# A change to a kernel

A Trainium2 kernel in raw Bass. Each change is traced through the code before it is run; then its result is given, and at the end why.

## The inputs

From the reference program:

~~~python
D_MODEL = 1024
BATCH = 1
SEQ = 256
DEPTH = 2
HEAD_DIM = 64
MIX_WIDTH = D_MODEL
N_HEADS_A = (MIX_WIDTH // 2) // (2 * HEAD_DIM)
DV_A = 2 * HEAD_DIM
N_HEADS_B = (MIX_WIDTH // 2) // HEAD_DIM
DILATED_PATTERNS = ((128, 1), (512, 4), (2048, 16))
N_HEADS_C = (MIX_WIDTH // 2) // HEAD_DIM
MOBA_BLOCK = 256
MOBA_TOPK = 3
MOBA_Q_CHUNK = 16
N_HEADS_D = (MIX_WIDTH // 2) // HEAD_DIM
FORGET_BIAS_INIT = 4.0
Q_BLOCK = 128
NUM_BUCKETS = 32
MAX_DISTANCE = 128
N_BIAS_HEADS = max(N_HEADS_A + N_HEADS_B, N_HEADS_C)
D_FF = -(-8 * D_MODEL // (3 * 256)) * 256
LN_EPS = 1e-5
DEEPNORM_ALPHA = (2 * DEPTH) ** 0.25
DEEPNORM_BETA = (8 * DEPTH) ** -0.25
ATTN_SCALE = HEAD_DIM ** -0.5
AB_SIZES = [N_HEADS_A * 2 * HEAD_DIM, N_HEADS_A * 2 * HEAD_DIM, N_HEADS_A * DV_A,
            N_HEADS_B * HEAD_DIM, N_HEADS_B * HEAD_DIM, N_HEADS_B * HEAD_DIM]
CD_SIZES = [N_HEADS_C * HEAD_DIM] * 3 + [N_HEADS_D * HEAD_DIM] * 3 + [N_HEADS_D]
IN_AB = sum(AB_SIZES)
NA_KH = 8
def setup_inputs(seed=0):
    out = dict(first_inputs(seed))
    for name, value in second_inputs(seed + 1).items():
        if name != "x":
            out[name + "_2"] = value
    return out
def setup_inputs(seed=0):
    import zlib
    import numpy as np
    out = dict(_drawn_inputs(seed))
    spreads = {}
    factors = {'b_ada': 3.955,
     'diff_subln_g': 8.0,
     'forget_b': 32.056,
     'b_ada_2': 2.797,
     'norm_g_2': 8.0,
     'qk_norm_g_2': 8.0,
     'na_rpb_2': 8.0,
     'wa_sink_2': 8.0}
    for name, (base, spread) in spreads.items():
        noise = np.random.default_rng([zlib.crc32(name.encode()), seed]).standard_normal(out[name].shape)
        drawn = base * np.exp(spread * noise) if base else spread * noise
        out[name] = jnp.asarray(drawn.astype(out[name].dtype))
    for name, factor in factors.items():
        out[name] = (out[name] * factor).astype(out[name].dtype)
    return out
~~~

## The kernel

This version passes the check below. Parts that the changes do not touch are left out, as marked.

~~~python
from contextlib import ExitStack
import numpy as np
import concourse.bass as bass
from concourse import mybir
F32 = mybir.dt.float32
F32R = mybir.dt.float32r
ALU = mybir.AluOpType
ACT = mybir.ActivationFunctionType
AX = mybir.AxisListType
P = 128
D = 1024
NT = D // P
T = 256
# ... lines 14 to 20 left out
SPLIT = 4
# ... lines 22 to 24 left out
SCALE = HD ** -0.5
LAMBDA_INIT = 0.8 - 0.6
NA_H = 8
RPB_H, RPB_W = 15, 31
NEG = -1e30
BIAS_L = 384
# ... lines 31 to 34 left out
NA_ROWS, NA_WIDTH = 7, 128
# ... lines 36 to 86 left out
class Tally:
    def __init__(self, sem, credit=0):
        self.sem, self.total, self.credit = sem, credit, credit
    def take(self, n):
        at = self.total
        self.total += n
        return at
# ... lines 94 to 104 left out
def each(eng, lo, hi, unroll, body, chain=None, links=0):
    for s in range(lo, hi):
        body(At(None, s, 1, 1))
class Chain:
    def __init__(self, eng, sem):
        self.eng, self.sem, self.k, self.reg, self.per = eng, sem, 0, None, 0
# ... lines 111 to 115 left out
    def mark(self, ins):
        self.k += 1
        ins.then_inc(self.sem, 1)
        return self.k
    def wait(self, k):
        self.eng.wait_ge(self.sem, self.reg * self.per + k if self.reg is not None else k)
    def link(self, ins):
        self.wait(self.mark(ins))
class Chunk:
    def __init__(self, n, kind, weight, k0, kt, c0, cw, order):
        self.n, self.kind, self.weight = n, kind, weight
# ... lines 127 to 131 left out
class Stage:
    def __init__(self, kind, *, ada=None, bias=None, bias_in=None, chunks=None, diff=None,
                 first=None, gain=None, gain_b=None, gate=None, groups=None, h_wait=None, half=None, hidden=None,
                 hi=None, host=None, items=None, koff=None, ktile=None, last_ln=None, layer=None, hosted=None,
                 mm=None, n=None, name=None, nblk=None, need=None, normed=None, o_wait=None, out=None, pairs=None,
                 q_in=None, qoff=None, qtile=None, ready=None, rmm=None, ro=None, root=None, rows=None, sums=None, scale=None,
                 shift=None, silu=None, sink=None, sq=None, steps=None, take=None, unroll=None, vblk=None,
                 vcol=None, vrow=None, vw=None, what=None, x=None, x_out=None, a32=None, halves=None, sub=None):
        self.kind, self.ada, self.bias, self.bias_in = kind, ada, bias, bias_in
        self.chunks, self.diff, self.first, self.gain, self.gain_b = chunks, diff, first, gain, gain_b
        self.gate, self.groups, self.h_wait, self.half, self.hidden = gate, groups, h_wait, half, hidden
        self.hi, self.host, self.items, self.koff, self.ktile = hi, host, items, koff, ktile
        self.last_ln, self.layer, self.hosted, self.mm, self.n = last_ln, layer, hosted, mm, n
        self.name, self.nblk, self.need, self.normed, self.o_wait, self.out = name, nblk, need, normed, o_wait, out
        self.pairs, self.q_in, self.qoff, self.qtile, self.ready = pairs, q_in, qoff, qtile, ready
        self.rmm, self.ro, self.root, self.rows, self.sums, self.scale = rmm, ro, root, rows, sums, scale
        self.shift, self.silu, self.sink, self.sq, self.steps = shift, silu, sink, sq, steps
        self.take, self.unroll, self.vblk, self.vcol, self.vrow = take, unroll, vblk, vcol, vrow
# ... lines 150 to 164 left out
        self.bias, self.sink, self.diff, self.out = bias, sink, diff, out
# ... lines 166 to 174 left out
def _build(nc, ctx, a, c, out):
    def sem(name):
        return ctx.enter_context(nc.semaphore(name))
    def sb(name, shape, dt=F32):
        return ctx.enter_context(nc.sbuf_tensor(name, shape, dt))
    X = sb("X", [P, NT, 2 * T])
    HH = sb("H_hi", [P, NT, 2 * T], F32R)
    HL = sb("H_lo", [P, NT, 2 * T], F32R)
# ... lines 183 to 185 left out
    T1 = sb("tmp1", [P, 2, 2 * T])
    T2 = sb("tmp2", [P, 2, 2 * T])
    RB = sb("rstd", [P, 2 * T])
# ... lines 189 to 196 left out
    G_COLS = sb("gain_cols", [P, 112])
    E_COLS = sb("head_gain_cols", [P, 9])
    AD = [sb("ada0", [P, 48, 1]), sb("ada1", [P, 48, 1]), sb("ada2", [P, 72, 2]), sb("ada3", [P, 72, 2])]
    GS = sb("gain_scale", [P, NT, 2])
# ... lines 201 to 208 left out
    MX = sb("min_part", [P, 4])
    NM = sb("neg_max", [P, 4])
# ... lines 211 to 230 left out
    BT = region("bias", [P, 4096])
# ... lines 232 to 241 left out
    XIN = region("x_rows", [P, 2, D])
    CIN = region("ctx_rows", [P, 2, D])
# ... lines 244 to 247 left out
    T5ROW = region("t5_rows", [N_T5, BIAS_L])
    RPB = region("rpb_rows", [NA_H, 2, NA_ROWS, NA_WIDTH])
    LROW = region("lambda_rows", [P, 4, HD])
    LPROD = region("lambda_prod", [P, 2, HD])
    FRAW = region("forget_raw", [P, KC, 8])
# ... lines 253 to 258 stand in the diff
    FD_MIN = PR[0:8, 1, 0:T]
    FD_ONE = PT[0:8, 0, 0:2, :]
    CUM = [BT[r:r + 8, 8 * T:9 * T] for r in (0, HD)]
    NCUM = [BT[r:r + 8, 9 * T:10 * T] for r in (0, HD)]
    CUMS = [BT[r:r + 8, 8 * T:10 * T] for r in (0, HD)]
    NEGSEL = [BT[r:r + 8, 10 * T:10 * T + 8 * P].rearrange("h (a p) -> h a p", a=8) for r in (0, HD)]
    BANK = [ctx.enter_context(nc.psum_tensor(f"bank{b}", [P, 512], F32)) for b in range(8)]
# ... lines 266 to 268 left out
    t5_dram = nc.dram_tensor("t5_skew", (T5_COPIES, N_T5, BIAS_L), F32, kind="Internal").ap()
    na_lines = nc.dram_tensor("na_lines", (2 * NA_H, NA_ROWS * NA_WIDTH), F32, kind="Internal").ap()
    na_dram = nc.dram_tensor("na_skew", (64, NA_LINE), F32, kind="Internal").ap()
# ... lines 272 to 274 left out
    piece_used = Tally(sem("piece_used"), SPLIT)
    ada_used, ada_sum, ada_out = sem("ada_used"), sem("ada_sum"), sem("ada_out")
    ev_act, ev_dve = Tally(sem("evac_act"), 2), Tally(sem("evac_dve"), 2)
    const_in, rows_in, setup_mm = sem("const_in"), sem("rows_in"), sem("setup_mm")
    tokens_in = sem("tokens_in")
    TURN_BANKS = (3, 4, 5, 6, 1, 0, 3, 4)
    setup_act, t5_rows, region_free = sem("x_turned"), sem("t5_rows_ready"), sem("lambda_done")
    skew_out, skew_src, na_out = sem("skew_out"), sem("skew_src"), sem("na_out")
# ... lines 283 to 289 stand in the diff
    silu_g, act32, act_hi = Tally(sem("silu_g")), Tally(sem("act32"), 1), Tally(sem("act_hi"))
    act_ready = Tally(sem("act_ready"), 1)
    bias_in = Tally(sem("bias_in"))
    fg_x, fg_abs, fg_exp = sem("forget_logit"), sem("forget_abs"), sem("forget_exp")
    fg_cum, fg_sel = sem("forget_cum"), sem("forget_select")
    fg_in, fg_hi, fg_lo, fg_mm = sem("forget_in"), sem("forget_hi_done"), sem("forget_lo_done"), sem("forget_logits")
    qn_sq, qn_sums, qn_root = Tally(sem("qknorm_sq")), Tally(sem("qknorm_sums")), Tally(sem("qknorm_root"))
    qn_rstd, qn_mm, qn_read = Tally(sem("qknorm_rstd")), Tally(sem("qknorm_mm")), Tally(sem("qknorm_read"), 2)
    spread_in = sem("spread_in")
    scores, nmax = Tally(sem("scores")), Tally(sem("neg_max_ready"))
    exp_done, sink_done = Tally(sem("exp_done"), 4), Tally(sem("sink_exp_done"))
    scaled, probs = Tally(sem("row_scale_ready")), Tally(sem("probs_ready"))
    second = Tally(sem("second_map_scaled"))
    turned, copied = Tally(sem("probs_turned")), Tally(sem("turned_copied"), 2)
    pv_done, o_done = Tally(sem("pv_done")), Tally(sem("o_done"), 2)
# ... lines 305 to 311 stand in the diff
    counts = {"a": 0}
    def view(w):
        return w.rearrange("(t p) n -> p t n", p=P)
    def chunk(kind, w, k0, kt, c0, cw=CW, order=None):
        ch = Chunk(len(CHUNKS), kind, w, k0, kt, c0, cw, order)
# ... lines 317 to 326 left out
    def group(engine):
        tally = ev_act if engine == "act" else ev_dve
        g = Group(n=len(GROUPS), tally=tally, done=tally.take(1) + 1)
# ... lines 330 to 334 left out
        m, at = ch.order
# ... lines 336 to 363 left out
        kind = it.what[0]
        return [12] if kind == "kv" else [(0 if kind == "q" else 8) + it.what[1] + j for j in range(2)] \
            if kind in "qk" else []
    def add(kind, **k):
        now = dict(h_wait=h_ready.total, o_wait=o_done.total, x=x_ready.total,
                   bias_in=bias_in.total, last_ln=False)
        PLAN.append(Stage(kind, **{**now, **k}))
        return PLAN[-1]
    def ada_run(n):
        add("ada", chunks=[ada_chunk() for _ in range(n)], hosted=len(ADA))
# ... lines 374 to 377 left out
    def mod(kind, ada, shift, scale, n, gain=None, gain_b=None, last_ln=False):
        s = add(kind, ada=ada, shift=shift, scale=scale, n=n, gain=gain, gain_b=gain_b, last_ln=last_ln,
                need=None if last_ln else need(ada, max(shift, scale)))
        if kind != "mod":
            s.x = x_ready.total
            s.stat_in, s.stat = stat_in.take(8), stat_mm.take(8)
            s.rstd = rstd_sq.take(1)
            if kind == "ln":
                s.mean, s.cen = mean_mm.take(1), centred.take(8)
        if kind == "ln":
# ... lines 388 to 394 stand in the diff
            g = chunk("g", view(w_in), 0, KC, CW * s)
            a1 = ada_chunk() if host and len(ADA) < sum(ADA_CHUNKS) else None
            u = chunk("g", view(w_in), 0, KC, DFF + CW * s)
            steps.append(Step(g=g, u=u, host=a1, gg=group("act"), ug=group("dve")))
        done = len(ADA) if steps[-1].host is None and host else None
        add("ffn_in", hosted=done, n=n, steps=steps, silu=silu_g.take(11), a32=act32.take(11), hi=act_hi.take(11),
            ready=act_ready.take(11), host=host)
# ... lines 402 to 406 left out
        add("proj", n=n, groups=groups, ada=ada, gate=gate, half=half, hidden=True, first=first,
            ready=act_ready.total, x_out=x_ready.take(1),
            need=need(ada, gate))
    def w_out(w, n, ada, gate, first, hosted):
# ... lines 411 to 413 left out
        add("proj", hosted=all_hosted, n=n, groups=groups, ada=ada, gate=gate, half=False, hidden=False, first=first,
            ready=o_done.total, x_out=x_ready.take(1),
            need=need(ada, gate))
    def qkv(w, items, n, hosted, q_n, layer):
        st = add("qkv", n=n, items=[], ready=h_ready.total, first=n == T, layer=layer)
# ... lines 419 to 426 left out
        st.done = ev_act.total
        if layer >= 2:
            st.sq, st.sums, st.root, st.rstd = qn_sq.take(13), qn_sums.take(13), qn_root.take(4), qn_rstd.take(4)
            st.rows = {t: q_n if t < 8 else n for t in range(13)}
            st.mm, st.take = {}, {}
            for at in sorted(QK_AT):
                for what in QK_AT[at]:
                    if what[0] in ("spread", "rope", "dup"):
                        st.mm[what], st.take[what] = qn_mm.take(1), qn_read.take(1)
            st.bias_in = bias_in.total + 16 * 34
        st.hosted = len(ADA)
        state.update(q_in=st.done, normed=None, hosted=st.hosted)
    def heads(qtile, ktile, vcol, out, bias, sink=None, diff=False, nblk=lambda qt: 4, qoff=0, koff=0, vblk=0,
              vrow=640, vw=P):
        return [Half(n=0, p=p, qt=qt, nb=nblk(qt), q=qtile(p), k=ktile(p), qoff=qoff, koff=koff, vblk=vblk,
                     vcol=vcol(p), vw=vw, vrow=vrow, bias=bias and (lambda hh, p=p, qt=qt: bias(p, hh, qt)),
                     sink=None if sink is None else sink(p), diff=diff, out=out(p))
                for p in range(4) for qt in range(2)]
    def attention(halves, sub=None):
        s = add("attn", halves=halves, sub=sub, **state)
        s.bias_in = bias_in.total
        for n, h in enumerate(halves):
            h.n = n
            h.u, h.ex = scores.take(2), exp_done.take(2)
            h.mx, h.sc = nmax.take(2), scaled.take(1)
            h.sk = sink_done.take(2) if h.sink is not None else None
            h.pb = probs.take(h.units)
# ... lines 454 to 460 left out
        at = 0
# ... lines 462 to 464 left out
    def causal_heads(q, k, vcol, out_tile, bias, diff=False):
        return heads(lambda p: q + p, lambda p: k + p, lambda p: vcol + P * p, lambda p: out_tile + p, bias,
                     diff=diff, nblk=lambda qt: qt + 1, vrow=D)
    def t5(h0):
        def bias(p, hh, qt):
# ... lines 470 to 531 left out
    def split_low(eng, at, f):
# ... lines 533 to 535 left out
        eng.tensor_tensor(WL[:, p.g % SPLIT, 0:p.kt * CW].rearrange("p (t n) -> p t n", n=CW),
                          raw_ap(ch.n, ch.kt, CW)[:, p.k0:p.k0 + p.kt, :],
                          WH[:, p.g % SPLIT, 0:p.kt * CW].rearrange("p (t n) -> p t n", n=CW).bitcast(F32),
                          ALU.subtract).then_inc(lo_done[p.g % 2], 1)
# ... lines 540 to 550 left out
        before = lambda s: CHUNKS[f(s).n - RAW]
# ... lines 552 to 562 left out
    act_waited, pool_waited, sp_waited = sem("act_waited"), sem("pool_waited"), sem("sp_waited")
    def wait_apart(eng, on, value, count):
        eng.wait_ge(on, value)
        eng.sem_inc(count, 1)
    block = ctx.enter_context(nc.Block())
    @block.sync
    def _(sp):
        def load(at, f):
            ch = f(at.u)
            wait_slot(sp, at, f)
            src = ch.weight[:, ch.k0:ch.k0 + ch.kt, bass.ds(at(lambda s: f(s).c0), ch.cw)]
            sp.dma_start(raw_ap(ch.n, ch.kt, ch.cw), src).then_inc(landed[ch.n % RAW], 16)
# ... lines 575 to 586 left out
        def bias(s, part, parts):
            if part == 0:
                sp.wait_ge(skew_out, 48)
                sp.wait_ge(region_free, 1)
                sp.wait_ge(h_ready.sem, s.h_wait)
                if s.what == "na":
                    sp.wait_ge(na_out, 16)
            if s.what == "t5":
                h0, n = s.rows
                tiles = [(CAUSAL[:, :], c["neg_causal"])]
                for r in range(0, P, T5_COPIES):
                    src = bass.AP(t5_dram.tensor, h0 * BIAS_L + P - 1 - r,
                                  [[N_T5 * BIAS_L - 1, T5_COPIES], [BIAS_L, n], [1, T]])
                    tiles.append((BT[r:r + T5_COPIES, 0:n * T].rearrange("p (h k) -> p h k", h=n), src))
            else:
                tiles, row = [], NA_ROWS * NA_WIDTH
                for q in range(4):
                    half, qt = q % 2, q // 2
                    for h in range(NA_H):
                        src = bass.AP(na_dram.tensor, (s.layer * NA_H + h) * row + (3 - q) * NA_WIDTH + 63,
                                      [[NA_LINE - 1, 64], [NA_WIDTH, 4], [1, 64]])
                        dst = BT[64 * half:64 * half + 64, 512 * h + T * qt:512 * h + T * qt + T]
                        tiles.append((dst.rearrange("p (i k) -> p i k", i=4), src))
                if part == 0:
                    for dst, src in ((SPREAD, c["head_spread"]), (COS[:, :], c["cos"]), (SIN[:, :], c["sin"]),
                                     (dup[0][:, :], c["dup0"]), (dup[1][:, :], c["dup1"])):
                        sp.dma_start(dst, src).then_inc(spread_in, 16)
                tiles += [(NEIGH[:, :], c["neg_neighbour"]), (WINDOW[:, :, :].rearrange("p q k -> p (q k)"), c["neg_window"])]
            for dst, src in tiles[len(tiles) * part // parts:len(tiles) * (part + 1) // parts]:
                sp.dma_start(dst, src).then_inc(bias_in.sem, 16)
        for s, after in zip(PLAN, PLAN[1:] + [None]):
# ... lines 618 to 620 left out
            elif s.kind == "qkv":
                for it in s.items:
# ... lines 623 to 625 left out
                    if 2 <= s.items.index(it) < 2 + parts:
                        bias(after, s.items.index(it) - 2, parts)
                    if it.host:
                        load_one(it.host)
            elif s.kind == "ffn_in":
                ffn_in(s)
            elif s.kind == "proj":
# ... lines 633 to 641 left out
    def _(pool):
        chain = Chain(pool, pool_chain)
        def const(dst, src):
            pool.dma_start(dst, src).then_inc(const_in, 16)
        def setup():
            for t in credited:
# ... lines 648 to 658 left out
            chain.link(pool.memset(RPB[:, :, :, :], 0.0))
            for l in range(2):
                pool.dma_start(RPB[:, l, :, 48:48 + RPB_W],
                               a["na_rpb_2"][l, :, 4:4 + NA_ROWS, :]).then_inc(skew_src, 16)
            pool.wait_ge(skew_src, 32)
            for l in range(2):
                src = RPB[:, l, :, :].rearrange("h i w -> h (i w)")
                pool.dma_start(na_lines[l * NA_H:(l + 1) * NA_H, :], src).then_inc(skew_out, 16)
            pool.dma_start(FRAW[:, :, :], view(a["w_in_cd"][0])[:, :, 3 * D:3 * D + 8]).then_inc(fg_in, 16)
# ... lines 668 to 683 stand in the diff
                pool.wait_ge(act_hi.sem, at(lambda k: s.hi + k + 1))
                pool.tensor_tensor(AL[:, bass.ds(t, 2), 0:s.n], T2[:, :, 0:s.n],
                                   AH[:, bass.ds(t, 2), 0:s.n].bitcast(F32), ALU.subtract
                                   ).then_inc(act_ready.sem, 1)
            each(pool, 0, 10, unroll(s), step)
            step(At(None, 10, 1, 1))
# ... lines 690 to 700 stand in the diff
                pool.dma_start(CUMS[1], CUMS[0]).then_inc(fg_sel, 16)
            elif s.kind == "attn":
                if s.sub:
                    pool.wait_ge(skew_out, 48)
                    pool.dma_start(na_dram, na_lines.rearrange("h w -> (h w)").rearrange("(o n) -> o n", o=1)
                                   .broadcast_to([64, NA_LINE])).then_inc(na_out, 16)
    @block.tensor
    def _(pe):
# ... lines 709 to 737 left out
        def features(at, f, grp, kt_all, k_base, xh, xl, n, width=2, left=None, ready=None, hook=None):
            ch = f(at.u)
            for i, pc in enumerate(ch.pieces):
# ... lines 741 to 753 left out
                ins.then_inc(piece_used.sem, 1)
# ... lines 755 to 767 left out
        def modulated(last):
            return lambda kk: pe.wait_ge(h_ready.sem, last - NT + kk + 1)
        def qk_norm(s, i, j):
            for what in QK_AT.get((i, j), ()):
# ... lines 772 to 780 left out
                elif kind in ("spread", "rope", "dup"):
                    pe.wait_ge(qn_read.sem, s.take[what] - 1)
# ... lines 783 to 789 left out
                    elif kind == "rope":
                        pe.wait_ge(qn_read.sem, s.take["spread", t] + 1)
                        ins = mm(o[:, 0:T], rotate[:, :], qk_tile(t)[:, 0:T], True, True)
                    else:
                        pe.wait_ge(qn_read.sem, s.take["rope", 12] + 1)
# ... lines 795 to 822 left out
        def ffn_in(s):
# ... lines 824 to 830 left out
            step(At(None, 0, 1, 1), modulated(s.h_wait))
# ... lines 832 to 834 left out
        def proj(s, norm):
# ... lines 836 to 838 left out
            def hidden(kk):
                if kk % 2 == 0:
                    pe.wait_ge(act_ready.sem, s.ready - NF // 2 + kk // 2 + 1)
# ... lines 842 to 856 left out
        def setup():
# ... lines 858 to 867 left out
            for i, b in enumerate(TURN_BANKS):
                src, k = (XIN, CIN)[i // 4], i % 4
# ... lines 870 to 876 left out
        def sums(s, m, done=None):
            for t in (2 * m, 2 * m + 1):
                if s.kind == "ln":
                    if done:
                        pe.wait_ge(ev_dve.sem, done)
# ... lines 882 to 886 left out
        def squares(s, t, bank):
            pe.wait_ge(stat_in.sem, s.stat_in + t + 1)
            mm(bank[:, 0:s.n], ones[:, :], T1[:, t % 2, 0:s.n], t == 0, t == NT - 1).then_inc(stat_mm.sem, 1)
# ... lines 890 to 903 left out
        def attn(s):
# ... lines 905 to 954 left out
            def sub_sums():
                for j in range(2):
                    pe.wait_ge(sub_sq, j + 1)
                    pe.wait_ge(copied.sem, s.sub_cp + j - 1)
                    mm(B_T[(s.sub_cp + j) % 2][:, :], ones[:, :], T1[:, j, :], True, True).then_inc(sub_mm, 1)
            pe.wait_ge(ev_act.sem, s.q_in)
# ... lines 961 to 982 left out
        for before, s, after in zip([None] + PLAN, PLAN, PLAN[1:] + [None]):
# ... lines 984 to 1002 left out
    def _(act):
        chain = Chain(act, act_chain)
        late = list(range(SPLIT))
        one = At(None, 0, 1, 1)
        def split(at, f):
# ... lines 1008 to 1010 left out
            act.wait_ge(piece_used.sem, at(lambda s: f(s).g + 1))
# ... lines 1012 to 1017 left out
        def used(at, f):
            act.wait_ge(piece_used.sem, at(lambda s: f(s).g + SPLIT + 1))
        def rows(dst, src):
            act.dma_start(dst, src).then_inc(rows_in, 16)
        def setup():
# ... lines 1023 to 1036 left out
            for dst, src in ((XIN, a["x"]), (CIN, a["ctx_2"])):
                act.dma_start(dst[:, :, :], src.rearrange("a (q p) d -> p (a q) d", p=P)).then_inc(tokens_in, 16)
# ... lines 1039 to 1044 left out
            for i, b in enumerate(TURN_BANKS):
                act.wait_ge(setup_mm, 3 + i)
                half = (i // 4) * T
                act.activation(X[:, 2 * (i % 4):2 * (i % 4) + 2, half:half + T],
# ... lines 1049 to 1053 left out
        def square(s, t):
            act.wait_ge(stat_mm.sem, s.stat + t - 1)
            act.activation(T1[:, t % 2, 0:s.n], X[:, t, 0:s.n], ACT.Square).then_inc(stat_in.sem, 1)
        def squares(s, m, done):
            if s.kind == "rms":
                act.wait_ge(ev_dve.sem, done)
                for t in (2 * m, 2 * m + 1):
                    square(s, t)
        def stats(s, before):
            act.wait_ge(x_ready.sem, s.x)
            for t in range(6 if s.kind == "rms" and before.kind == "proj" else 0, NT):
                if s.kind == "ln":
                    act.wait_ge(centred.sem, s.cen + t + 1)
                square(s, t)
            act.wait_ge(stat_mm.sem, s.stat + NT)
            bank, eps = (B_T[0], EPS[:, 0:1]) if s.kind == "ln" else (B_STAT, EPS[:, 1:2])
            act.activation(RB[:, 0:s.n], bank[:, 0:s.n], ACT.Sqrt, bias=eps, scale=1.0 / D).then_inc(rstd_sq.sem, 1)
# ... lines 1071 to 1090 stand in the diff
                (r, k), w = place(t), s.rows[t]
                if r:
                    act.wait_ge(qn_sums.sem, s.sums + ROUND_END[r - 1])
                act.activation(SQUARES[k][:, 0:w], pair[j][:, 0:w], ACT.Square).then_inc(qn_sq.sem, 1)
        def qk_roots(s, i, j):
            for kind, r in QK_AT.get((i, j), ()):
                if kind == "sums":
                    rows = slice(0, 32 * len(ROUNDS[r]))
# ... lines 1099 to 1101 left out
                    act.activation(RB[rows, :], B_STAT[rows, :], ACT.Sqrt, bias=EPS[rows, 1:2], scale=1.0 / HD
                                   ).then_inc(qn_root.sem, 1)
        def qkv(s):
            if s.layer == 0:
                act.wait_ge(skew_out, 48)
            for i, it in enumerate(s.items):
# ... lines 1108 to 1116 left out
                if kind in "qk":
                    dst, t = (QB if kind == "q" else KB), it.what[1]
                    for j in range(2):
                        ins = act.activation(dst[:, t + j, 0:n], pair[j][:, 0:n], ACT.Copy,
                                             scale=-SCALE if s.first and kind == "q" else 1.0)
                elif kind == "v":
# ... lines 1123 to 1134 left out
                ins.then_inc(ev_act.sem, 1)
        def ffn_in(s):
            n = s.n
            def hidden_hi(at):
                t = at(lambda k: 2 * k)
                wait_apart(act, act32.sem, at(lambda k: s.a32 + k + 1), act_waited)
                act.activation(AH[:, bass.ds(t, 2), 0:n], T2[:, :, 0:n], ACT.Copy).then_inc(act_hi.sem, 1)
            def step(at):
# ... lines 1143 to 1146 left out
                act.wait_ge(act32.sem, at(lambda k: s.a32 + k))
                act.activation(T1[:, 0, 0:n], PAIR[gg.n % 2][0][:, 0:n], ACT.Silu)
                act.activation(T1[:, 1, 0:n], PAIR[gg.n % 2][1][:, 0:n], ACT.Silu).then_inc(silu_g.sem, 1)
                act.wait_ge(silu_g.sem, at(lambda k: s.silu + k + 1))
                act.sem_inc(ev_act.sem, 1)
# ... lines 1152 to 1163 left out
        def forget_logs():
            act.wait_ge(fg_mm, 1)
            act.activation(FD, B_STAT[0:8, 0:T], ACT.Identity, bias=FB[:, 0:1]).then_inc(fg_x, 1)
            act.wait_ge(fg_abs, 1)
            chain.link(act.activation(FD_ABS, FD_ABS, ACT.Exp, scale=-1.0))
            act.activation(FD_ABS, FD_ABS, ACT.Ln, bias=1.0).then_inc(fg_exp, 1)
        def attn(s):
            hs = s.halves
            def exp(h):
# ... lines 1173 to 1179 left out
                for hh in range(2) if h.sink is not None else ():
                    act.activation(ES[:, first + hh:first + hh + 1], SINK[:, h.sink + hh:h.sink + hh + 1], ACT.Exp,
                                   bias=NM[:, first + hh:first + hh + 1]).then_inc(sink_done.sem, 1)
# ... lines 1183 to 1203 left out
            def sub_roots():
                for j in range(2):
                    act.wait_ge(sub_mm, j + 1)
                    ins = act.activation(T2[:, j, :], B_T[(s.sub_cp + j) % 2][:, :], ACT.Sqrt, bias=EPS[:, 0:1],
                                         scale=1.0 / P)
# ... lines 1209 to 1220 left out
        for before, s, after in zip([None] + PLAN, PLAN, PLAN[1:] + [None]):
# ... lines 1222 to 1243 left out
    def _(dve):
        chain = Chain(dve, dve_chain)
# ... lines 1246 to 1254 left out
        def used(at, f):
            dve.wait_ge(piece_used.sem, at(lambda s: f(s).g + SPLIT + 1))
        def ada(at, f, part=0, parts=1):
# ... lines 1258 to 1266 left out
            for k in range(AK * part // parts, AK * (part + 1) // parts):
                for v in range(nv):
# ... lines 1269 to 1272 left out
                    else:
                        chain.wait(closed["acc"][v])
# ... lines 1275 to 1277 left out
            if part == parts - 1:
                chain.wait(closed["acc"][nv - 1])
                dve.sem_inc(ada_used, 1)
        def ahead_of(at, f, host=None, hook=None):
# ... lines 1282 to 1292 left out
        def columns(g):
            m, at = ADA[AG * g].order
            nv, n = vectors(ADA[AG * g]), AW // P
            bias = (B1 if m < 2 else B2)[:, m % 2, :]
            dve.wait_ge(ada_sum, g + 1)
            b = bias[:, n * at:n * at + n]
            col = ACC[:, g % 2, 0, 0:n * nv]
            chain.link(dve.tensor_reduce(col, B_ADA[:, 0:P * nv].rearrange("p (c i) -> p c i", i=32), AX.X, ALU.add,
# ... lines 1301 to 1306 left out
            dve.scalar_tensor_tensor(out=o, in0=i, scalar=1.0 / 32, in1=b, op0=ALU.mult, op1=ALU.add
                                     ).then_inc(ada_out, 1)
        def setup():
# ... lines 1310 to 1318 left out
            dve.tensor_copy(G_COLS[:, :], b0[:, 264:376])
            chain.link(dve.tensor_copy(E_COLS[:, :], b0[:, 376:385]))
            dve.sem_inc(cols_done, 1)
            for j in (1, 2, 4, 5):
                dve.tensor_scalar(B1[:, :, 8 * j:8 * j + 8], B1[:, :, 8 * j:8 * j + 8], 1.0, None, ALU.add)
            for j in (1, 4, 7):
                dve.tensor_scalar(B2[:, :, 8 * j:8 * j + 8], B2[:, :, 8 * j:8 * j + 8], 1.0, None, ALU.add)
            dve.tensor_scalar(E_COLS[:, 0:1], E_COLS[:, 0:1], 1.0 - LAMBDA_INIT, None, ALU.mult)
            for k in (1, 3, 5, 7):
                ins = dve.tensor_scalar(E_COLS[:, k:k + 1], E_COLS[:, k:k + 1], -SCALE, None, ALU.mult)
            dve.wait_ge(const_in, 16 * 9)
            ins = dve.tensor_scalar(NSINK[:, :], SINK[:, :], -1.0, None, ALU.mult)
            chain.link(ins)
            dve.wait_ge(silu_done, 1)
        def lambdas():
            dve.wait_ge(setup_mm, 2)
            dve.scalar_tensor_tensor(out=T5ROW[:, :], in0=BANK[2][0:N_T5, 0:BIAS_L], scalar=-1.0, in1=T5MASK[:, :],
                                     op0=ALU.mult, op1=ALU.add).then_inc(t5_rows, 1)
            pairs = LROW[:, :, :].rearrange("p (a b) d -> p a b d", b=2)
            chain.link(dve.tensor_tensor(LPROD[:, :, :], pairs[:, :, 0, :], pairs[:, :, 1, :], ALU.mult))
            dve.tensor_reduce(LAM[:, 0:2], LPROD[:, :, :], AX.X, ALU.add).then_inc(lam_sum, 1)
            dve.wait_ge(lam_exp, 1)
            ins = dve.scalar_tensor_tensor(out=LAM[:, 4:5], in0=LAM[:, 3:4], scalar=LAMBDA_INIT, in1=LAM[:, 2:3],
                                           op0=ALU.subtract, op1=ALU.subtract)
            chain.link(ins)
            dve.wait_ge(fg_hi, 1)
            dve.tensor_tensor(FL[:, :, :], FRAW[:, :, :], FH[:, :, :].bitcast(F32), ALU.subtract).then_inc(fg_lo, 1)
# ... lines 1346 to 1353 stand in the diff
            if rms:
# ... lines 1355 to 1360 stand in the diff
                    dve.scalar_tensor_tensor(out=X[:, t, 0:n], in0=B_STAT[:, 0:n], scalar=-1.0 / D, in1=X[:, t, 0:n],
                                             op0=ALU.mult, op1=ALU.add).then_inc(centred.sem, 1)
                dve.wait_ge(centred.sem, s.cen + NT)
# ... lines 1364 to 1396 stand in the diff
            n = s.n
            def step(at):
                ahead_of(at, lambda k: s.steps[k].g, (lambda k: s.steps[k].host) if s.steps[at.u].host else None)
                ahead_of(at, lambda k: s.steps[k].u)
                used(at, lambda k: s.steps[k].u.pieces[-1])
                dve.wait_ge(silu_g.sem, at(lambda k: s.silu + k + 1))
                dve.wait_ge(act_ready.sem, at(lambda k: s.ready + k))
                pair = PAIR[s.steps[at.u].ug.n % 2]
                for j in range(2):
                    ins = dve.tensor_tensor(T2[:, j, 0:n], T1[:, j, 0:n], pair[j][:, 0:n], ALU.mult)
                ins.then_inc(act32.sem, 1)
                dve.wait_ge(act32.sem, at(lambda k: s.a32 + k + 1))
                dve.sem_inc(ev_dve.sem, 1)
            each(dve, 0, 11, 2, step)
            if s.hosted:
                close(s.hosted)
        def proj(s):
            n, ad = s.n, AD[s.ada]
            dve.wait_ge(ada_out, s.need)
            for m, g in enumerate(s.groups):
# ... lines 1417 to 1420 left out
                if m == 0 and s.half:
                    chain.link(dve.tensor_scalar(GS[:, :, 0:n // T], ad[:, 8 * s.gate:8 * s.gate + 8, 0:n // T], 0.5,
                                                 None, ALU.mult))
                if s.first:
                    for j in range(2):
                        t = 2 * m + j
                        ins = dve.tensor_scalar(T2[:, j, 0:n], pair[j][:, 0:n], ad[:, 8 * s.gate + t, :], None, ALU.mult)
                    chain.link(ins)
                    ins = dve.scalar_tensor_tensor(out=X[:, 2 * m:2 * m + 2, 0:n], in0=X[:, 2 * m:2 * m + 2, 0:n],
                                                   scalar=ALPHA, in1=T2[:, :, 0:n], op0=ALU.mult, op1=ALU.add)
                else:
                    for j in range(2):
                        t = 2 * m + j
                        for v in range(n // T):
                            cols = slice(v * T, v * T + T)
                            gate = GS[:, t, v:v + 1] if s.half else ad[:, 8 * s.gate + t, v:v + 1]
                            ins = dve.scalar_tensor_tensor(out=X[:, t, cols], in0=pair[j][:, cols], scalar=gate,
                                                           in1=X[:, t, cols], op0=ALU.mult, op1=ALU.add)
                chain.link(ins)
# ... lines 1440 to 1443 left out
        def sub_norm():
            dve.wait_ge(sub_rt, 1)
            for j in range(2):
                o, r = OF[:, 2 * j:2 * j + 2, :], T2[:, j, :].rearrange("p (t n) -> p t n", t=2)
                chain.link(dve.reciprocal(r, r))
                chain.link(dve.scalar_tensor_tensor(out=o, in0=o, scalar=E_COLS[:, 0:1], in1=r, op0=ALU.mult,
                                                    op1=ALU.mult))
                chain.link(dve.tensor_copy(HH[:, 2 * j:2 * j + 2, 0:T], o))
                chain.link(dve.tensor_tensor(HL[:, 2 * j:2 * j + 2, 0:T], o,
                                             HH[:, 2 * j:2 * j + 2, 0:T].bitcast(F32), ALU.subtract))
        def forget_cum():
# ... lines 1455 to 1460 left out
            chain.link(dve.drain())
# ... lines 1462 to 1465 left out
            dve.tensor_scalar(NCUM[0], CUM[0], -1.0, None, ALU.mult).then_inc(fg_cum, 1)
        def qk_norm(s, i, j):
            for what in QK_AT.get((i, j), ()):
                kind, t = what
                if kind == "recip":
                    rows = slice(0, 32 * len(ROUNDS[t]))
                    dve.wait_ge(qn_root.sem, s.root + t + 1)
                    dve.reciprocal(RB[rows, :], RB[rows, :]).then_inc(qn_rstd.sem, 1)
# ... lines 1474 to 1495 left out
        def attn(s):
            dve.wait_ge(bias_in.sem, s.bias_in)
            hs = s.halves
            def maxima(h):
# ... lines 1500 to 1502 left out
                for hh in range(2) if free else ():
                    j = first + hh
                    dve.wait_ge(scores.sem, h.u + hh + 1)
                    o, src = (MX if h.bias else NM)[:, j:j + 1], BANK[j][:, free]
# ... lines 1507 to 1516 left out
                for hh in range(2) if h.bias else ():
                    j, w = first + hh, min(nk, T)
                    if free:
                        chain.wait(marks[hh])
# ... lines 1521 to 1542 left out
            def join(h):
                first, nk = 2 * (h.n % 2), P * h.nb
                dve.wait_ge(second.sem, h.second + 1)
                dve.scalar_tensor_tensor(out=PR[:, first, 0:nk], in0=PR[:, first, 0:nk], scalar=RI[:, first:first + 1],
                                         in1=PR[:, first + 1, 0:nk], op0=ALU.mult, op1=ALU.add).then_inc(probs.sem, 1)
            def take(h, pair):
                o = B_O[pair % 2][:, 0:T]
                dve.wait_ge(pv_done.sem, h.pv + 1)
                if h.diff:
                    dve.tensor_copy(OF[:, h.out, :], o).then_inc(o_done.sem, 1)
                else:
                    hi, lo = HH[:, h.out, h.qoff:h.qoff + T], HL[:, h.out, h.qoff:h.qoff + T]
                    chain.link(dve.tensor_copy(hi, o))
                    dve.tensor_tensor(lo, o, hi.bitcast(F32), ALU.subtract).then_inc(o_done.sem, 1)
# ... lines 1557 to 1622 left out
~~~

## The check

Each version is built for the chip and then run in the instruction-level simulator with its race detector on. The run must end, and the outputs must be finite and agree with the reference within bounds. A version can fail by a data race, a semaphore race, a deadlock, NaN or inf, wrong values, a read of memory that it has not written, or a refusal by the build. The simulator fills memory that was never written with NaN and refuses most reads of bytes that still belong to an earlier tile.

## Change 1, to the kernel above

~~~diff
--- before.py
+++ after.py
@@ -253,6 +253,8 @@
     assert used["at"] <= nc.sbuf_usable_end
     OUTR = XIN
     SPREAD = PR[:, 0, 0:P]
+    NORM_TILE = [T1[:, 0, :], T1[:, 1, :], T2[:, 0, :], T2[:, 1, :]]
+    NORM_HALF, FULL_HALF = ([t[:, k % 2, T * (k // 2):T * (k // 2) + T] for k in range(4)] for t in (T1, T2))
     SQUARES = [T1[:, 0, :], T1[:, 1, :], T2[:, 0, :], T2[:, 1, :]]
     FD = PR[0:8, 0, 0:T]
     FD_ABS = PR[0:8, 0, T:2 * T]
@@ -283,7 +285,7 @@
     silu_done, cols_done = sem("silu_done"), sem("cols_done")
     lam_sum, lam_exp = sem("lambda_sums"), sem("lambda_exp")
     h_ready = Tally(sem("h_ready"), 2)
-    mod_src, mod_hi, mod_t2 = Tally(sem("mod_src")), Tally(sem("mod_hi")), Tally(sem("mod_t2"), 2)
+    mod_src, mod_hi, x_norm = Tally(sem("mod_src")), Tally(sem("mod_hi")), Tally(sem("x_normed"))
     centred = Tally(sem("centred"))
     stat_in, stat_mm = Tally(sem("stat_in")), Tally(sem("stat_mm"), 2)
     rstd_sq, mean_mm, x_ready = Tally(sem("rstd_sqrt")), Tally(sem("mean_mm")), Tally(sem("x_ready"))
@@ -305,7 +307,7 @@
     sub_sq, sub_mm, sub_rt = sem("sub_sq"), sem("sub_mm"), sem("sub_root")
     dve_chain, act_chain, pool_chain = sem("dve_chain"), sem("act_chain"), sem("pool_chain")
     out_mm, out_cp, out_dma = sem("out_mm"), sem("out_cp"), sem("out_dma")
-    credited = [piece_used, ev_act, ev_dve, h_ready, mod_t2, act32, stat_mm, act_ready,
+    credited = [piece_used, ev_act, ev_dve, h_ready, act32, stat_mm, act_ready,
                  exp_done, copied, o_done, qn_read]
     CHUNKS, PIECES, GROUPS, ADA = [], [], [], []
     W = {"ada": [a["w_ada"][0], a["w_ada"][1], a["w_ada_2"][0], a["w_ada_2"][1]]}
@@ -388,7 +390,8 @@
             s.x_out = x_ready.take(1)
         if not last_ln:
             s.src = mod_src.take(8) if kind != "mod" else None
-            s.hi, s.t2, s.h = (t.take(8) for t in (mod_hi, mod_t2, h_ready))
+            s.hi, s.h = mod_hi.take(8), h_ready.take(8)
+            s.xn = x_norm.take(8) if kind == "ln" else None
     def ffn(w_in, w_out, n, ada, gate, half, hosted, first):
         steps, host = [], hosted
         for s in range(NF // 2):
@@ -668,16 +671,6 @@
             pool.wait_ge(t5_rows, 1)
             pool.dma_start(t5_dram.rearrange("r n l -> n r l"),
                            T5ROW[:, None, :].broadcast_to([N_T5, T5_COPIES, BIAS_L])).then_inc(skew_out, 16)
-        def low(s):
-            def tile(at):
-                par = at.u % 2
-                t = at(lambda k: k)
-                pool.wait_ge(mod_hi.sem, at(lambda k: s.hi + k + 1))
-                pool.wait_ge(mod_t2.sem, at(lambda k: s.t2 + k + 1))
-                pool.tensor_tensor(HL[:, bass.ds(t, 1), 0:s.n], T2[:, par:par + 1, 0:s.n],
-                                   HH[:, bass.ds(t, 1), 0:s.n].bitcast(F32), ALU.subtract
-                                   ).then_inc(h_ready.sem, 1)
-            each(pool, 0, 8, 2, tile)
         def ffn_in(s):
             def step(at):
                 t = at(lambda k: 2 * k)
@@ -690,11 +683,10 @@
         for s in PLAN:
             if s.kind == "setup":
                 setup()
-            elif s.kind in ("mod", "ln", "rms") and not s.last_ln:
-                low(s)
             elif s.kind == "ffn_in":
                 ffn_in(s)
             elif s.kind == "qkv" and s.layer == 1:
+                pool.wait_ge(h_ready.sem, s.h_wait)
                 for sel in NEGSEL:
                     pool.dma_start(sel, c["neg_select"].rearrange("h (a p) -> h a p", a=8)).then_inc(fg_sel, 16)
                 pool.wait_ge(fg_cum, 2)
@@ -1071,20 +1063,27 @@
         def modulate(s):
             act.wait_ge(ada_out, s.need)
             ad = AD[s.ada]
-            def tile(at):
-                par, t = at.u % 2, at(lambda k: k)
+            for t in range(NT):
+                src = NORM_TILE[t % 4] if s.kind == "rms" else NORM_HALF[t % 4]
                 if s.kind != "mod":
-                    act.wait_ge(mod_src.sem, at(lambda k: s.src + k + 1))
-                wait_apart(act, h_ready.sem, at(lambda k: s.h + k - 1), act_waited)
+                    act.wait_ge(mod_src.sem, s.src + t + 1)
                 for v in range(s.n // T):
-                    cols = slice(v * T, v * T + T)
-                    src = T1[:, par, cols] if s.kind == "rms" else \
-                        X[:, bass.ds(t, 1), cols].rearrange("p o n -> p (o n)")
-                    sc = GS[:, bass.ds(t, 1), v] if s.kind == "rms" else ad[:, bass.ds(at(lambda k: 8 * s.scale + k), 1), v]
-                    sh = ad[:, bass.ds(at(lambda k: 8 * s.shift + k), 1), v]
-                    ins = act.activation(T2[:, par, cols], src, ACT.Identity, bias=sh, scale=sc)
-                ins.then_inc(mod_t2.sem, 1)
-            each(act, 0, 8, 2, tile)
+                    cols, sh = slice(v * T, v * T + T), ad[:, 8 * s.shift + t, v:v + 1]
+                    if s.kind == "rms":
+                        ins = act.activation(HH[:, t, cols], src[:, cols], ACT.Identity, bias=sh)
+                    elif s.kind == "ln":
+                        ins = act.activation(HH[:, t, cols], src[:, cols], ACT.Identity, bias=GS[:, t, 1:2],
+                                             scale=GS[:, t, 0:1])
+                    else:
+                        ins = act.activation(HH[:, t, cols], X[:, t, cols], ACT.Identity, bias=sh,
+                                             scale=ad[:, 8 * s.scale + t, v:v + 1])
+                ins.then_inc(mod_hi.sem, 1)
+                if s.kind == "ln":
+                    act.activation(X[:, t, 0:T], src[:, 0:T], ACT.Identity,
+                                   bias=G_COLS[:, s.gain_b + t:s.gain_b + t + 1],
+                                   scale=G_COLS[:, s.gain + t:s.gain + t + 1]).then_inc(x_norm.sem, 1)
+            if s.kind == "ln":
+                act.wait_ge(x_norm.sem, s.xn + NT)
         def qk_squares(s, it):
             pair = PAIR[it.grp.n % 2]
             for j, t in enumerate(item_tiles(it)):
@@ -1346,8 +1345,6 @@
             dve.wait_ge(fg_lo, 1)
             dve.sem_inc(region_free, 1)
             dve.wait_ge(setup_act, 8)
-        def flat(ap):
-            return ap.rearrange("p o n -> p (o n)")
         def norm(s):
             n, ad = s.n, AD[s.ada]
             rms = s.kind == "rms"
@@ -1355,6 +1352,12 @@
                 nv = n // T
                 g = G_COLS[:, s.gain:s.gain + 8][:, :, None].broadcast_to([P, 8, nv])
                 chain.link(dve.tensor_tensor(GS[:, :, 0:nv], ad[:, 8 * s.scale:8 * s.scale + 8, 0:nv], g, ALU.mult))
+            if s.kind == "ln" and not s.last_ln:
+                g, b = G_COLS[:, s.gain:s.gain + 8], G_COLS[:, s.gain_b:s.gain_b + 8]
+                sc, sh = (ad[:, 8 * k:8 * k + 8, 0] for k in (s.scale, s.shift))
+                dve.tensor_tensor(GS[:, :, 0], sc, g, ALU.mult)
+                chain.link(dve.tensor_tensor(GS[:, :, 1], sc, b, ALU.mult))
+                chain.link(dve.tensor_tensor(GS[:, :, 1], GS[:, :, 1], sh, ALU.add))
             if s.kind == "ln":
                 dve.wait_ge(mean_mm.sem, s.mean + 1)
                 for t in range(NT):
@@ -1364,33 +1367,55 @@
             if s.kind != "mod":
                 dve.wait_ge(rstd_sq.sem, s.rstd + 1)
                 chain.link(dve.reciprocal(RB[:, 0:n], RB[:, 0:n]))
-            linked = s.kind == "ln"
-            def tile(at):
-                par, t = at.u % 2, at(lambda k: k)
-                x = flat(X[:, bass.ds(t, 1), 0:n])
-                if s.kind != "mod":
+            def scaled_tile(t):
+                if rms:
+                    if t >= 4:
+                        dve.wait_ge(h_ready.sem, s.h + t - 3)
+                    for v in range(n // T):
+                        cols = slice(v * T, v * T + T)
+                        ins = dve.scalar_tensor_tensor(out=NORM_TILE[t % 4][:, cols], in0=X[:, t, cols],
+                                                       scalar=GS[:, t, v:v + 1], in1=RB[:, cols], op0=ALU.mult,
+                                                       op1=ALU.mult)
+                    ins.then_inc(mod_src.sem, 1)
+                elif s.kind == "ln":
+                    x = NORM_HALF[t % 4][:, :]
+                    if t >= 4 and not s.last_ln:
+                        dve.wait_ge(x_norm.sem, s.xn + t - 3)
+                    ins = dve.tensor_tensor(x, X[:, t, 0:n], RB[:, 0:n], ALU.mult)
                     if not s.last_ln:
-                        dve.wait_ge(mod_t2.sem, at(lambda k: s.t2 + k - 1))
-                    ins = dve.tensor_tensor(T1[:, par, 0:n], x, RB[:, 0:n], ALU.mult)
-                    if rms:
                         ins.then_inc(mod_src.sem, 1)
                     else:
                         chain.link(ins)
-                        ins = dve.tensor_scalar(x, T1[:, par, 0:n],
-                                                G_COLS[:, bass.ds(at(lambda k: s.gain + k), 1)],
-                                                G_COLS[:, bass.ds(at(lambda k: s.gain_b + k), 1)], ALU.mult, ALU.add)
-                        if s.last_ln:
-                            return
-                        ins.then_inc(mod_src.sem, 1)
-                    dve.wait_ge(mod_src.sem, at(lambda k: s.src + k + 1))
-                for v in range(n // T):
-                    cols = slice(v * T, v * T + T)
-                    src = T1[:, par, cols] if rms else flat(X[:, bass.ds(t, 1), cols])
-                    sc = GS[:, bass.ds(t, 1), v] if rms else ad[:, bass.ds(at(lambda k: 8 * s.scale + k), 1), v]
-                    sh = ad[:, bass.ds(at(lambda k: 8 * s.shift + k), 1), v]
-                    ins = dve.tensor_scalar(flat(HH[:, bass.ds(t, 1), cols]), src, sc, sh, ALU.mult, ALU.add)
-                ins.then_inc(mod_hi.sem, 1)
-            each(dve, 0, 8, 2, tile, chain if linked else None, 2)
+                        chain.mark(dve.tensor_scalar(X[:, t, 0:n], x, G_COLS[:, s.gain + t:s.gain + t + 1],
+                                                     G_COLS[:, s.gain_b + t:s.gain_b + t + 1], ALU.mult, ALU.add))
+            def low_tile(t):
+                if rms:
+                    dve.wait_ge(mod_hi.sem, s.hi + t + 1)
+                    for v in range(n // T):
+                        cols = slice(v * T, v * T + T)
+                        ins = dve.scalar_tensor_tensor(out=HL[:, t, cols], in0=NORM_TILE[t % 4][:, cols],
+                                                       scalar=ad[:, 8 * s.shift + t, v:v + 1],
+                                                       in1=HH[:, t, cols].bitcast(F32), op0=ALU.add, op1=ALU.subtract)
+                else:
+                    full = FULL_HALF[t % 4][:, :]
+                    if s.kind == "ln":
+                        dve.wait_ge(mod_src.sem, s.src + t + 1)
+                        x, sc, sh = NORM_HALF[t % 4][:, :], GS[:, t, 0:1], GS[:, t, 1:2]
+                    else:
+                        x, sc, sh = X[:, t, 0:n], ad[:, 8 * s.scale + t, :], ad[:, 8 * s.shift + t, :]
+                    if t >= 4:
+                        dve.wait_ge(h_ready.sem, s.h + t - 3)
+                    chain.link(dve.tensor_scalar(full, x, sc, sh, ALU.mult, ALU.add))
+                    dve.wait_ge(mod_hi.sem, s.hi + t + 1)
+                    ins = dve.tensor_tensor(HL[:, t, 0:n], full, HH[:, t, 0:n].bitcast(F32), ALU.subtract)
+                ins.then_inc(h_ready.sem, 1)
+            for t in range(NT + 1):
+                if t < NT:
+                    scaled_tile(t)
+                if t and not s.last_ln:
+                    low_tile(t - 1)
+            if s.kind == "ln" and not s.last_ln:
+                dve.wait_ge(x_norm.sem, s.xn + NT)
             if s.kind == "ln":
                 dve.drain().then_inc(x_ready.sem, 1)
         def ffn_in(s):
~~~

### Trace

**1. The diff, hunk by hunk.**
- Names: `NORM_TILE` is four 512-column tiles over T1 and T2. `NORM_HALF` and `FULL_HALF` are four 256-column halves of T1 and of T2.
- Semaphores: `mod_t2` (credit 2) becomes `x_norm` (no credit), and the credited list loses it.
- Plan: `s.t2` goes; `s.xn` exists for ln only.
- Pool: `low` is removed, and a wait on `h_ready` is added before the NEGSEL loads of layer 1.
- ScalarE `modulate`: writes HH directly and increments `mod_hi`; for ln it also writes X and increments `x_norm`.
- VectorE `norm`: GS columns for ln, then `scaled_tile` and `low_tile` skewed by one; it writes HL and increments `h_ready`.

**2. Slices.** For k = 0..3 the halves are row 0 columns 0:256, row 1 columns 0:256, row 0 columns 256:512, row 1 columns 256:512. They are disjoint, and T1 is `[P, 2, 512]`. A half holds only n = 256. The ln and mod paths take `ad[:, ..., :]` or column 0 of `ada0`/`ada1`, shaped `[P, 48, 1]`, one vector, which matches n = T. The rms path uses the 512-column tiles and a loop over v, as `ada2` and `ada3` require.

**3. Does h_ready still count right?** Its total starts at 2, so the first stage has s.h = 2 and tile k ends at 2+k+1. Pool's credit and VectorE's increments now come from different engines. Could tiles 0 to 2 reach 3 with no credit? VectorE setup has `dve.wait_ge(const_in, 16 * 9)`, increments that come from Pool DMAs. The body of the credit loop and the const loads are left out, so their order is not printed; `o_done` is already credited and incremented by VectorE in just this shape. No printed line shows a way past the credit.

**4. The rms loop, by hand.**
- t=0: VectorE writes T1 row 0 and sets `mod_src` to src+1.
- t=1: it writes T1 row 1, then `low_tile(0)` waits for `mod_hi` ≥ hi+1. ScalarE raises that after its wait for src+1, so VectorE's own write is complete before it reads it.
- t=4: it waits for `h_ready` ≥ s.h+1. `low_tile(0)` was issued in trip 1, so this can be met, and that tile's ScalarE read finished before `mod_hi`. Reuse of slot 0 is ordered.
- t=7 waits for s.h+4, from `low_tile(3)` in trip 4. Trip 8 runs only `low_tile(7)`.
- With n = 512 only the second v instruction signals. The Trainium skill's PSUM page calls the ScalarE and VectorE queues strict FIFO, but issue order alone would not be completion. Each stream here is one engine's in-order pipeline, and the removed HH write signalled in the same manner; the removed form passed the detector.

**5. The ln loop, by hand.**
- t=0: `X * RB` goes to T1 half 0, `mod_src` src+1. ScalarE writes HH tile 0 (`mod_hi`), then X tile 0 (`x_norm`).
- Trip 1: `low_tile(0)` waits on `mod_src`, links the write of T2 half 0, waits on `mod_hi`, then subtracts.
- t=4: `x_norm` ≥ xn+1 shows the second ScalarE reader done. `low_tile(0)` had already waited for the first reader, and its own read was linked. All three readers of half 0 are covered.
- `low_tile(4)` overwrites T2 half 0 after `h_ready` ≥ s.h+1, which the subtract of tile 0 raises.
- X is overwritten by ScalarE after `mod_src`, hence after VectorE read that tile. PE's mean and ScalarE's squares precede `rstd_sq`.
- At the end VectorE waits for `x_norm` ≥ xn+8 before `dve.drain().then_inc(x_ready.sem, 1)`, so later X readers see ScalarE's writes.

**6. last_ln.** No ScalarE tile runs, `s.xn` is absent, and each use of it sits behind `not s.last_ln`. At t=4 the write to half 0 follows the link at t=1, whose chain count is above the mark of tile 0's `tensor_scalar`. The chain cannot reach that count without the mark. The reuse is closed, and the drain closes the tail.

**7. GS before ada is visible?** The ln prologue reads `ad` on VectorE with no wait on `ada_out` inside `norm`. The columns are written by VectorE itself. The removed tile code read the same columns with no such wait inside `norm` either, though after `mean_mm`, and rms reads them right at its start. The proj stage ahead ends its X updates with `chain.link(ins)`, which covers earlier VectorE work. Whether a `close` follows that is in lines left out and is not guessed. GS column 1 is linked before its in-place add, and that link also follows column 0.

**8. Deadlock?** VectorE now waits on ScalarE in the mod stage too, and ScalarE waits for `ada_out` ≥ need. VectorE read the same `ad` columns in that stage before, so their producers stand earlier in its queue. ScalarE's other waits are `mod_src`, raised one tile ahead of `low_tile`, and its own `x_norm`. No cycle appears.

**9. Waits removed with Pool's `low`.** Pool used to reach layer 1's NEGSEL loads only after that layer's H tiles; `pool.wait_ge(h_ready.sem, s.h_wait)` restores it, so BT's earlier bias is no longer in use. `ffn_in` on Pool writes AL after `act_hi`, which follows ScalarE, `act32`, and PE's new groups, hence PE's older AL reads. The `na_dram` broadcast keeps its `skew_out` wait and signals `na_out`.

**10. HH and HL against other users.** ScalarE's HH writes follow `mod_src`, which follows the proj that consumed the old HH. PE's wait on `h_ready` covers ScalarE's HH too, since VectorE waited on `mod_hi` first. Later ScalarE writes of T1 and T2 (Silu, SQUARES) follow PE groups that needed all eight tiles. Setup uses of T1, T2 or HH before the mod stage are left out.

**11. Values and operands.** ln: x·(sc·g) + (sc·b + sh) equals sc·(x·g + b) + sh. rms: GS holds sc·g and the shift is added on both engines. The low part subtracts the HH actually stored, so rounding differences between engines are absorbed. Bias and scale are `[P, 1]`. ScalarE already writes an F32R tile through AH. All VectorE inputs start at partition 0.

**12. Weighing.** The riskiest access is VectorE's rewrite of NORM_HALF while ScalarE still has two reads of it; `dve.wait_ge(x_norm.sem, s.xn + t - 3)` together with the earlier `mod_hi` wait closes it. The remaining doubt is the unprinted order of `ada` columns before ln's GS. The forecast is a pass.

Verdict before the run: it passes the check (chance of passing: 85 in 100).

### Result

The version passed the check.

## Why change 1 passed

A near version failed with a data race:

~~~text
RaceCondition: Single-core race (core 0)
READ(hidden_lo_50) without proper synchronization with prior op WRITE(bias_56) that updates forget_select to 16, but this READ only waited on forget_select >= 0. The prior op is SDMA packets on SWDGE queue 0 (qPoolDynamic) engines 0,1,2,3,4,5,6,7 (#16 on engine 0).
Prior Instruction I-1270 :  PL DMACopy out=[dt.float32@bias_56_set+2560:[[4096, 8], [1, 1024]]] in=[dt.float32@const_neg_select_dram_set:[[1024, 8], [1, 1024]]] queue=qPoolDynamic mode=Copy oob_is_err=True cce_op=AluOpType.bypass single_packet=False ant_dge_precooked=False  update:S[forget_select]+=16
[cut]
~~~

From that version to this one (the hunks that bear on the fault; 5 others are left out):

~~~diff
--- before.py
+++ after.py
@@ -685,4 +687,5 @@
                 ffn_in(s)
             elif s.kind == "qkv" and s.layer == 1:
+                pool.wait_ge(h_ready.sem, s.h_wait)
                 for sel in NEGSEL:
                     pool.dma_start(sel, c["neg_select"].rearrange("h (a p) -> h a p", a=8)).then_inc(fg_sel, 16)
~~~

The weak place is the removed Pool `low`. Its `mod_hi` waits also kept Pool back before a layer 1 `qkv`. Without them Pool leaves `ffn_in` after its last `AL` write and could issue the NEGSEL loads while the feed-forward `proj` is still reading `AL`.

The line that keeps it right is `pool.wait_ge(h_ready.sem, s.h_wait)`. `s.h_wait` is the `h_ready` total when the stage is planned, so it includes all eight H tiles of the norm before it. VectorE raises each of those counts only after it has read the `X` that `proj` finished, hence after the matmuls.

The near version lacks that line. Its message shows a Pool DMA writing `bias_56` from element 2560, 8 partitions by 1024: `10 * T` = 2560, which is `NEGSEL[0]`. It collides with a read of `hidden_lo_50`. The region layout is left out, but the message shows that those bytes are shared; `hidden_lo` is likely `AL`, and the unnamed reader likely a TensorE matmul of `proj`.

The rule comes from the message and the code: the read had waited only for `forget_select >= 0`, so nothing ordered it against the DMA. In the kernel before the change, `low` with its `mod_hi` waits gave that order.

The trace in hindsight. The forecast was right. Step 9 decided it: it found that removing `low` removed an order before NEGSEL and named the wait that restores it. Its reason, "so BT's earlier bias is no longer in use", is not false, but it misses the hazard. The bytes at stake, by the message, are those of `hidden_lo_50`, which `proj` likely reads. Its remark on `AL` covers Pool's own writes, not the DMA over the same bytes. Step 12 therefore called the NORM_HALF reuse the riskiest access, where the near run broke at NEGSEL.

Recounted and sound: `h_ready` 2+k+1, s.h+4 at t=7, three readers of half 0. Step 10 is too wide where it says that ScalarE's HH writes follow `mod_src`: in the `mod` stage `modulate` skips that wait. Steps 3, 7 and 10 left doubts on left-out lines; the pass settles those for the simulator only. Chip behaviour is not run.

To carry over. When a block with waits is removed from a queue, check what that queue issues next, and against every tile that shares the written bytes, not only the tile named as destination.
